# A change to a kernel

A Trainium2 kernel in Tile for eight cores. Each change is traced through the code before it is run; then its result is given, and at the end why.

## The inputs

From the reference program:

~~~python
D_MODEL = 1024
BATCH = 1
SEQ = 256
DEPTH = 2
GRID_W = 64
CTX_LEN = 256
D_FF = 2816
CONV_WIDTH = 31
CONV_PAD = (CONV_WIDTH - 1) // 2
N_Q_HEADS = 16
N_KV_HEADS = 4
HEAD_DIM = 64
WINDOW = 128
BLOCK = 128
ROPE_BASE = 10000.0
NORM_EPS = 1e-6
N_MOD = 9
N_CONV_LAYERS = (DEPTH + 1) // 2
N_ATTN_LAYERS = DEPTH // 2
Q_DIM = N_Q_HEADS * HEAD_DIM
KV_DIM = N_KV_HEADS * HEAD_DIM
kernel_name = "hybrid_conv_swa_macaron_prefix_trunk"
_drawn_inputs = setup_float32
def setup_float32(seed: int = 0) -> dict:
    key = jax.random.key(0)
    ks = jax.random.split(key, 32)
    f32 = jnp.float32
    def nrm(k, shape, s):
        return jax.random.normal(k, shape, f32) * s
    D, F = D_MODEL, D_FF
    NC, NA = N_CONV_LAYERS, N_ATTN_LAYERS
    return {
        "x": nrm(ks[0], (BATCH, SEQ, D), 1.0),
        "c": nrm(ks[1], (BATCH, D), 1.0),
        "ctx": nrm(ks[2], (BATCH, CTX_LEN, D), 1.0),
        "c_ctx": nrm(ks[3], (D,), 1.0),
        "norm_g": 1.0 + nrm(ks[4], (DEPTH, 3, D), 0.05),
        "ada_w": nrm(ks[5], (DEPTH, D, N_MOD * D), D ** -0.5),
        "ada_b": nrm(ks[6], (DEPTH, N_MOD * D), 0.02),
        "ffn1_wi": nrm(ks[7], (DEPTH, D, 2 * F), D ** -0.5),
        "ffn1_wo": nrm(ks[8], (DEPTH, F, D), F ** -0.5),
        "ffn2_wi": nrm(ks[9], (DEPTH, D, 2 * F), D ** -0.5),
        "ffn2_wo": nrm(ks[10], (DEPTH, F, D), F ** -0.5),
        "conv_pw1_w": nrm(ks[11], (NC, D, 2 * D), D ** -0.5),
        "conv_pw1_b": nrm(ks[12], (NC, 2 * D), 0.02),
        "conv_dw_w": nrm(ks[13], (NC, CONV_WIDTH, D), CONV_WIDTH ** -0.5),
        "conv_dw_b": nrm(ks[14], (NC, D), 0.02),
        "conv_ln_g": 1.0 + nrm(ks[15], (NC, D), 0.05),
        "conv_ln_b": nrm(ks[16], (NC, D), 0.02),
        "conv_pw2_w": nrm(ks[17], (NC, D, D), D ** -0.5),
        "conv_pw2_b": nrm(ks[18], (NC, D), 0.02),
        "attn_w_qkv": nrm(ks[19], (NA, D, Q_DIM + 2 * KV_DIM), D ** -0.5),
        "attn_w_o": nrm(ks[20], (NA, Q_DIM, D), Q_DIM ** -0.5),
        "attn_sink": nrm(ks[21], (NA, N_Q_HEADS), 1.0),
        "final_g": 1.0 + nrm(ks[22], (D,), 0.05),
    }
def setup_float32(seed=0):
    import zlib
    import numpy as np
    out = dict(_drawn_inputs(seed))
    spreads = {}
    factors = {'conv_pw1_b': 8.0,
     'conv_dw_b': 5.915,
     'conv_ln_g': 2.692,
     'conv_ln_b': 7.995,
     'conv_pw2_b': 4.608,
     'attn_sink': 24.715}
    for name, (base, spread) in spreads.items():
        noise = np.random.default_rng([zlib.crc32(name.encode()), seed]).standard_normal(out[name].shape)
        drawn = base * np.exp(spread * noise) if base else spread * noise
        out[name] = __import__('jax').numpy.asarray(drawn.astype(out[name].dtype))
    for name, factor in factors.items():
        out[name] = (out[name] * factor).astype(out[name].dtype)
    return out
def setup_inputs():
    return {k: jnp.asarray(v).astype(jnp.bfloat16) for k, v in setup_float32(0).items()}
~~~

## The kernel

This version passes the check below.

~~~python
import numpy as np
import ml_dtypes
import concourse.bass as bass
from concourse import mybir
BF = mybir.dt.bfloat16
F32 = mybir.dt.float32
AF = mybir.ActivationFunctionType
ALU = mybir.AluOpType
AX = mybir.AxisListType
D = 1024
EPS = 1e-6
WARM = 0.0
KT = [128, 128, 96]
FO = [0, 128, 256]
def input_shard_spec():
    all8 = ("core_a", "core_b", "hbm")
    return {
        "c": (None, all8),
        "c_ctx": (all8,),
        "ada_w": (None, all8, None),
        "ffn1_wo": (None, all8, None),
        "ffn2_wo": (None, all8, None),
        "conv_dw_w": (None, None, all8),
        "conv_dw_b": (None, all8),
        "attn_w_o": (None, all8, None),
        "attn_sink": (None, all8),
    }
def _consts():
    bf = ml_dtypes.bfloat16
    ident = np.eye(128, dtype=np.float32)
    ones = np.ones((128, 128), np.float32)
    mean = np.full((128, 128), 1.0 / D, np.float32)
    perm = np.zeros((128, 128), np.float32)
    for hd in range(2):
        for a in range(2):
            for f in range(16):
                lo = hd * 64 + a * 32 + f
                hi = lo + 16
                perm[hi, lo] = -1.0
                perm[lo, hi] = 1.0
    sel = np.zeros((128, 128), np.float32)
    permk = np.zeros((128, 128), np.float32)
    for o in range(128):
        sel[o % 64, o] = 1.0
        permk[0:64, o] = perm[0:64, o % 64]
    i = np.arange(128)[:, None]
    j = np.arange(128)[None, :]
    m0 = np.where(j > i, -1e30, 0.0).astype(np.float32)
    m1 = np.where(j < i, -1e30, 0.0).astype(np.float32)
    cb = np.concatenate([ident, ones, mean, perm, m0, m1, sel, permk], axis=1).astype(bf)
    pos = np.arange(256)
    row, col = pos // 64, pos % 64
    inv = (np.float32(10000.0) ** (-np.arange(16, dtype=np.float32) / 16)).astype(np.float32)
    C = np.zeros((128, 256), np.float32)
    S = np.zeros((128, 256), np.float32)
    for p in range(128):
        d = p % 64
        a, f = d // 32, d % 16
        ang = ((row if a == 0 else col).astype(np.float32) * inv[f]).astype(np.float32)
        C[p] = np.cos(ang)
        S[p] = np.sin(ang)
    return cb, np.concatenate([C, S], axis=1)
class Sched:
    def __init__(self, tok):
        self.free = dict(pe=0.0, v=0.0, a=0.0, g=0.0, dma=0.0, sp=0.0)
        self.tok = dict(tok)
        self.flags = {}
        self.threads = []
        self.tl = 0.0
        self.last = None
        self.warm = None
        self.n = 0
    def spawn(self, gen, prio, at=None):
        cond = next(gen, None)
        if cond is not None:
            self.n += 1
            self.threads.append([gen, prio, self.tl if at is None else at, cond, self.n])
    def set(self, name, at=None):
        self.flags[name] = self.tl if at is None else at
    def op(self, eng, occ, lat=None):
        start = self.tl
        if self.last is not None and self.last != eng:
            start += 0.18 if self.last == "pe" else 0.1
        start = max(start, self.free[eng])
        self.free[eng] = start + occ
        self.tl = start + (occ if lat is None else lat)
        self.last = eng
    def run(self):
        while self.threads:
            best = None
            elig = []
            for th in self.threads:
                eng, tk, needs = th[3]
                if tk is not None and self.tok[tk] <= 0:
                    continue
                t = max(th[2], self.free[eng])
                ok = True
                for f in needs:
                    if f not in self.flags:
                        ok = False
                        break
                    t = max(t, self.flags[f])
                if ok:
                    elig.append((t, th))
                    best = t if best is None else min(best, t)
            if best is None:
                raise RuntimeError("stuck: " + str([th[3] for th in self.threads]))
            t, th = min((e for e in elig if e[0] <= best + 0.05), key=lambda e: (e[1][1], e[0], e[1][4]))
            eng, tk, _ = th[3]
            if tk is not None:
                self.tok[tk] -= 1
            if eng == "pe" and self.warm is not None:
                self.warm(t - self.free["pe"])
            self.tl = t
            self.last = None
            cond = next(th[0], None)
            if cond is None:
                self.threads.remove(th)
            else:
                th[2], th[3] = self.tl, cond
def _n(ap):
    n = 1
    for d in list(ap.shape)[1:]:
        n *= int(d)
    return n
class Eng:
    def __init__(self, S, eng, tag):
        self._s, self._e, self._t = S, eng, tag
    def __getattr__(self, name):
        f = getattr(self._e, name)
        S, tag = self._s, self._t
        def call(*a, **k):
            o = k.get("out", a[0] if a else None)
            if name == "tensor_reduce":
                o = k["in_"]
            n = _n(o)
            if tag == "v":
                S.op("v", 0.06 + n * 1.05e-3, 0.16 + n * 1.05e-3)
            elif tag == "a":
                S.op("a", 0.07 + n * 0.8e-3, 0.17 + n * 0.8e-3)
            elif tag == "g":
                S.op("g", 0.1 + n * 2e-3, 0.2 + n * 2e-3)
            elif tag == "pe":
                S.op("pe", 0.06)
            return f(*a, **k)
        return call
def kernel(tc, ins, outs):
    nc = tc.nc
    out = outs[0]
    cb_np, rope_np = _consts()
    cb_d = nc.inline_tensor(cb_np, name="const_bf")
    rope_d = nc.inline_tensor(rope_np, name="const_rope")
    pid = nc.sync.partition_id()
    ET = mybir.EngineType
    I32 = mybir.dt.int32
    from contextlib import ExitStack
    with ExitStack() as es:
        P = es.enter_context(tc.sbuf_pool(name="P", bufs=1))
        W2 = es.enter_context(tc.sbuf_pool(name="W2", bufs=2))
        PG = es.enter_context(tc.psum_pool(name="PG", bufs=3))
        PY = es.enter_context(tc.psum_pool(name="PY", bufs=2))
        PS = es.enter_context(tc.psum_pool(name="PS", bufs=2))
        PD = es.enter_context(tc.psum_pool(name="PD", bufs=1))
        S = Sched(dict(g=3, y=2, s=2))
        V, A, G, SP = Eng(S, nc.vector, "v"), Eng(S, nc.scalar, "a"), Eng(S, nc.gpsimd, "g"), nc.sync
        TR = Eng(S, nc.tensor, "pe")
        last_mm = [None]
        def mm(o, lhsT, rhs, start, stop):
            i = nc.tensor.matmul(o, lhsT=lhsT, rhs=rhs, start=start, stop=stop)
            S.op("pe", max(0.028, _n(rhs) * 0.419e-3))
            last_mm[0] = i
            return i
        def load(o, i_, kb, gate=True, eng=None):
            d = (eng or SP).dma_start(out=o, in_=i_)
            S.op("sp", 0.36)
            t = max(S.tl + 1.0, S.free["dma"]) + kb * 2.95e-3
            S.free["dma"] = t
            if gate and last_mm[0] is not None:
                tc.add_manual_dep(
                    d.ins, last_mm[0].ins.name,
                    mybir.DependencyInfo(mybir.DependencyClass.Sync, mybir.DependencyReason.DATA),
                    reason="load gate")
            return t + 0.9
        def give(tk):
            S.tok[tk] += 1
        cb = P.tile([128, 1024], BF, name="cb")
        ident, ones, mean_w, perm = (cb[:, i * 128:(i + 1) * 128] for i in range(4))
        masks = [cb[:, 512:640], cb[:, 640:768]]
        sel, permk = cb[:, 768:896], cb[:, 896:1024]
        rope = P.tile([128, 512], F32, name="rope")
        vrows = P.tile([48, 128], BF, name="vrows")
        wrows = P.tile([66, 128], BF, name="wrows")
        brows = P.tile([72, 2, 128], BF, name="brows")
        ccol = P.tile([128, 2], BF, name="ccol")
        csil = P.tile([128, 2], BF, name="csil")
        xrow = P.tile([64, 1024], BF, name="xrow")
        sinkb = P.tile([128, 2], BF, name="sinkb")
        sinkf = P.tile([128, 2], F32, name="sinkf")
        ada = P.tile([128, 9216], BF, name="ada")
        wi = [P.tile([128, 8, 704], BF, name=f"wi{i}") for i in range(3)]
        wi.append(wi[0])
        wo = [P.tile([128, 3, 1024], BF, name=f"wo{i}") for i in range(3)]
        wo.append(wo[0])
        pw1 = P.tile([128, 8, 256], BF, name="pw1")
        pw2 = P.tile([128, 8, 1024], BF, name="pw2")
        wqk = P.tile([128, 8, 256], BF, name="wqk")
        wao = P.tile([128, 1024], BF, name="wao")
        hbuf = [P.tile([128, 8, 8, 32], BF, name=f"hbuf{s}") for s in range(2)]
        rbuf = [P.tile([128, 8, 256], BF, name=f"rbuf{s}") for s in range(2)]
        ysb = [P.tile([128, 8, 8, 32], BF, name=f"ysb{s}") for s in range(2)]
        cbuf = [P.tile([128, 8, 32], BF, name=f"cbuf{s}") for s in range(2)]
        ub = [P.tile([128, 8, 32], BF, name=f"ub{s}") for s in range(2)]
        hs = [P.tile([128, 256], BF, name=f"hs{s}") for s in range(2)]
        adar = [P.tile([128, 8, n * 2], F32, name=f"adar{i}") for i, n in enumerate((16, 24, 32, 72))]
        obuf = P.tile([128, 8, 256], BF, name="obuf")
        xr = [ysb[s][:].rearrange("p a b c -> p (a b c)").rearrange("p (t d) -> p t d", t=2) for s in range(2)]
        PT = P.tile([128, 2, 4, 256], BF, name="PT")
        SP.dma_start(out=ccol[:, 0:1], in_=ins["c"][0:1, :].rearrange("a p -> p a"))
        nc.scalar.dma_start(out=ccol[:, 1:2], in_=ins["c_ctx"].rearrange("(p a) -> p a", a=1))
        S.free["sp"] = 0.4
        S.set("c", 2.2)
        def rows(n_, i):
            return ins[n_][i].rearrange("(k p) f -> p k f", p=128)
        def wi_piece(i, part):
            src = rows("ffn1_wi" if i % 2 == 0 else "ffn2_wi", i // 2)
            off = pid * 352 + (2816 if part % 2 else 0)
            c0 = 352 * (part % 2)
            k0 = 4 * (part // 2)
            return (wi[i][:, k0:k0 + 4, c0:c0 + 352], src[:, k0:k0 + 4, bass.ds(off, 352)], 360)
        def wo_piece(i, part):
            src = ins["ffn1_wo" if i % 2 == 0 else "ffn2_wo"][i // 2]
            if part < 2:
                return (wo[i][:, part, :], src[part * 128:(part + 1) * 128, :], 256)
            return (wo[i][0:96, 2, :], src[256:352, :], 192)
        def ada_piece(l, c0):
            return (ada[:, c0:c0 + 1024], ins["ada_w"][l, :, c0:c0 + 1024], 256)
        def own(n_):
            return ins[n_][0, bass.ds(pid * 32, 32), :]
        items = [
            ("ada00", (), ada_piece(0, 0)),
            ("ada0", (), ada_piece(0, 1024)),
            ("cb0", (), (cb[:, 0:256], cb_d[:, 0:256], 64)),
            ("x00", (), (xr[0][:, 0, :], ins["x"][0, 0:128, :], 256)),
            ("x01", (), (xr[0][:, 1, :], ins["x"][0, 128:256, :], 256)),
            ("vr", (), (vrows[0:48, :], ins["norm_g"].rearrange("l i (k p) -> (l i k) p", p=128), 12)),
            ("br", (), (brows[:], ins["ada_b"].rearrange("l (t p) -> t l p", p=128), 36)),
        ]
        items += [(f"wi0{p_}", (), wi_piece(0, p_)) for p_ in range(4)]
        items += [(f"x1{t}", (), (xr[1][:, t, :], ins["ctx"][0, t * 128:(t + 1) * 128, :], 256)) for t in range(2)]
        items += [(f"ada{c + 1}", (), ada_piece(0, 2048 + c * 1024)) for c in range(3)]
        items += [(f"wo0{p_}", (), wo_piece(0, p_)) for p_ in range(3)]
        items += [("xo0", (), (xrow[0:32, :], own("x"), 64)),
                  ("xo1", (), (xrow[32:64, :], own("ctx"), 64)),
                  ("pb0", (), (wrows[64:65, :], ins["conv_pw1_b"][0:1, bass.ds(pid * 128, 128)], 8)),
                  ("pb1", (), (wrows[65:66, :], ins["conv_pw1_b"][0:1, bass.ds(pid * 128 + 1024, 128)], 8))]
        items += [(f"ada{c + 4}", (), ada_piece(0, 5120 + c * 1024)) for c in range(4)]
        p1 = rows("conv_pw1_w", 0)
        items += [("pw10", (), (pw1[:, :, 0:128], p1[:, :, bass.ds(pid * 128, 128)], 512)),
                  ("pw11", (), (pw1[:, :, 128:256], p1[:, :, bass.ds(pid * 128 + 1024, 128)], 512))]
        p2 = rows("conv_pw2_w", 0)
        items += [(f"pw2{c}", (), (pw2[:, c, :], p2[:, c, :], 256)) for c in range(8)]
        items += [(f"wi1{p_}", (), wi_piece(1, p_)) for p_ in range(4)]
        items += [(f"wo1{p_}", (), wo_piece(1, p_)) for p_ in range(3)]
        items += [(f"adb{c}", ("ada_l0_done",), ada_piece(1, c * 1024)) for c in range(9)]
        items += [(f"wi2{p_}", (), wi_piece(2, p_)) for p_ in range(4)]
        items += [(f"wo2{p_}", (), wo_piece(2, p_)) for p_ in range(3)]
        qkv = rows("attn_w_qkv", 0)
        half = pid // 2
        items += [("wq", (), (wqk[:, :, 0:128], qkv[:, :, bass.ds(pid * 128, 128)], 512)),
                  ("wk", (), (wqk[:, :, 128:192], qkv[:, :, bass.ds(half * 64 + 1024, 64)], 256)),
                  ("wv", (), (wqk[:, :, 192:256], qkv[:, :, bass.ds(half * 64 + 1280, 64)], 256)),
                  ("rope", (), (rope[:], rope_d[:, :], 256)),
                  ("sink", (), (sinkb[:], ins["attn_sink"][0:1, :].to_broadcast([128, 2]), 8)),
                  ("wao", (), (wao[:], ins["attn_w_o"][0], 256))]
        items += [(f"wi3{p_}", ("f00_gu", "f01_gu"), wi_piece(3, p_)) for p_ in range(4)]
        items += [(f"wo3{p_}", ("f00_wo", "f01_wo"), wo_piece(3, p_)) for p_ in range(3)]
        def loader():
            n = 0
            for name, needs, (o, i_, kb) in items:
                yield ("sp", None, needs)
                S.tl = max(S.tl, S.free["dma"] - (1.5 if n < 24 else 0.2))
                S.set(name, load(o, i_, kb, gate=n >= 12))
                n += 1
        for n_, r0 in (("conv_ln_g", 0), ("conv_ln_b", 8), ("conv_pw2_b", 16)):
            nc.gpsimd.dma_start(out=wrows[r0:r0 + 8, :], in_=ins[n_][0].rearrange("(k p) -> k p", p=128))
        nc.gpsimd.dma_start(out=wrows[24:32, :], in_=ins["final_g"].rearrange("(k p) -> k p", p=128))
        nc.gpsimd.dma_start(out=wrows[32:63, :], in_=ins["conv_dw_w"][0])
        nc.gpsimd.dma_start(out=wrows[63:64, :], in_=ins["conv_dw_b"][:, :])
        nc.gpsimd.dma_start(out=cb[:, 256:], in_=cb_d[:, 256:])
        vec = P.tile([128, 192], F32, name="vec")
        wec = P.tile([128, 66], F32, name="wec")
        gn32 = vec[:, 0:48]
        fg32 = P.tile([128, 8], F32, name="fg32")
        hb = P.tile([128, 2], F32, name="hb")
        wdw = P.tile([128, 31], BF, name="wdw")
        dwd = P.tile([128, 31, 128], BF, name="dwd")
        xs = [P.tile([128, 8, 32], F32, name=f"xs{s}") for s in range(2)]
        mod = [P.tile([128, 72, 2], F32, name=f"mod{l}") for l in range(2)]
        Am = [[P.tile([128, 8, 2], F32, name=f"A{l}{i}") for i in range(3)] for l in range(2)]
        Gm = [[P.tile([128, 8, 2], F32, name=f"G{l}{i}") for i in range(3)] for l in range(2)]
        gb = P.tile([128, 8, 2], F32, name="gb")
        act_t = [P.tile([128, 3, 256], BF, name=f"act{s}") for s in range(2)]
        upad = [P.tile([128, 286], BF, name=f"upad{s}") for s in range(2)]
        qT = [P.tile([128, 256], BF, name=f"qT{h}") for h in range(2)]
        kT = P.tile([128, 512], BF, name="kT")
        vsb = P.tile([128, 4, 2, 128], BF, name="vsb")
        epsr = P.tile([128, 64], BF, name="epsr")
        nc.vector.memset(epsr[:], 0.0)
        for col, val in ((0, D * EPS), (32, EPS)):
            rem = np.float32(val)
            for row in range(3):
                part = np.float32(ml_dtypes.bfloat16(rem))
                nc.vector.memset(epsr[row * 32:row * 32 + 1, col:col + 32], float(part))
                rem = np.float32(rem - part)
        for s in range(2):
            nc.gpsimd.memset(upad[s][:], 0.0)
        nc.gpsimd.memset(qT[0][64:128, :], 0.0)
        nc.gpsimd.memset(qT[1][0:64, :], 0.0)
        nc.gpsimd.memset(vsb[:], 0.0)
        junk = PD.tile([128, 512], F32, name="junk")
        def warm(gap):
            if "x00" not in S.flags or gap < 0.5:
                return
            for _ in range(int(gap * WARM / 0.214)):
                nc.tensor.matmul(junk[:], lhsT=ident, rhs=hs[0][:].unsqueeze(1).to_broadcast([128, 2, 256]), start=True, stop=True)
        S.warm = None
        shared = hbuf + rbuf + cbuf + adar + [obuf]
        cc = es.enter_context(tc.collective(
            replica_groups=[list(range(8))], shared_outs=[t[:] for t in shared], sems=32))
        semi = [0]
        def bcast(dst, src, acq, kb, repeat=None, rearrange=None):
            sem = cc.sems[semi[0]]
            semi[0] += 1
            inc = cc.remote_dma_broadcast_einops(dst, src, remote_sem=sem, repeat=repeat, rearrange=rearrange)
            cc.wait_inc(sem, inc, acquire=[acq])
            S.op("g", 0.15)
            t = max(S.tl + 0.1, S.free["dma"]) + 0.1 + kb * 2.75e-3
            S.free["dma"] = t
            S.tl = t + 0.85
            S.last = None
        def ada_vec(l, t0, t1, idx, needs, flag, outs_, step=72):
            n = t1 - t0
            yield ("pe", "s", needs)
            ps = PS.tile([128, 512], F32, name="adaps", tag="s")
            for t in range(t0, t1):
                if t > t0 and (t - t0) % step == 0:
                    yield ("pe", None, ())
                mm(ps[:, (t - t0) * 2:(t - t0) * 2 + 2], ada[:, t * 128:(t + 1) * 128], csil[:], True, True)
            part = P.tile([128, n * 2], F32, name=f"adapart{idx}")
            yield ("v", None, ())
            V.tensor_copy(out=part[:], in_=ps[:, 0:n * 2])
            give("s")
            if idx == 2:
                S.set("ada_l0_done")
            yield ("g", None, ())
            bcast(adar[idx][:], part[:], adar[idx][:], n * 8, repeat="R p f -> S p R f")
            yield ("v", None, ("vec",))
            dst = mod[l][:, t0:t1, :]
            V.tensor_reduce(out=dst.rearrange("p t s -> p (t s)"),
                            in_=adar[idx][:].rearrange("p r c -> p c r"), axis=AX.X, op=ALU.add)
            yield ("v", None, ())
            b = vec[:, 48 + l * 72 + t0:48 + l * 72 + t1].unsqueeze(2).to_broadcast([128, n, 2])
            V.tensor_tensor(out=dst, in0=dst, in1=b, op=ALU.add)
            for kind, i in outs_:
                if kind == "A":
                    g = gn32[:, (l * 3 + i) * 8:(l * 3 + i) * 8 + 8].unsqueeze(2).to_broadcast([128, 8, 2])
                    sc = mod[l][:, (3 * i + 1) * 8:(3 * i + 2) * 8, :]
                    V.scalar_tensor_tensor(out=Am[l][i][:], in0=sc, scalar=1.0, in1=g, op0=ALU.add, op1=ALU.mult)
                else:
                    gt = mod[l][:, (3 * i + 2) * 8:(3 * i + 3) * 8, :]
                    V.tensor_scalar(out=Gm[l][i][:], in0=gt, scalar1=(1.0 if i == 1 else 0.5), scalar2=None, op0=ALU.mult)
                S.set(f"{kind}{l}{i}")
            S.set(flag)
        def ada_thread():
            yield from ada_vec(0, 0, 16, 0, ("ada00", "ada0", "csil"), "m0", [("A", 0)])
            yield from ada_vec(0, 16, 40, 1, ("ada1", "ada2", "ada3"), "m1", [("G", 0), ("A", 1)])
            yield from ada_vec(0, 40, 72, 2, ("ada4", "ada5", "ada6", "ada7"), "m2", [("G", 1), ("A", 2), ("G", 2)], 16)
            yield ("v", None, ("wec",))
            V.tensor_tensor(out=gb[:], in0=Gm[0][1][:], in1=wec[:, 16:24].unsqueeze(2).to_broadcast([128, 8, 2]), op=ALU.mult)
            S.set("gb")
            yield from ada_vec(1, 0, 72, 3, tuple(f"adb{c}" for c in range(9)), "m3",
                               [("A", 0), ("G", 0), ("A", 1), ("G", 1), ("A", 2), ("G", 2)], 16)
        def csil_thread():
            yield ("a", None, ("c",))
            S.tl += 1.3
            A.activation(csil[:], ccol[:], AF.Silu)
            S.set("csil")
        def vec_thread():
            yield ("pe", "s", ("vr", "br", "cb0"))
            vp = PS.tile([128, 512], BF, name="vp", tag="s")
            TR.transpose(vp[:, 0:48], vrows[:], ident[0:48, 0:48])
            for l in range(2):
                TR.transpose(vp[:, 48 + l * 72:120 + l * 72], brows[:, l, :], ident[0:72, 0:72])
            yield ("v", None, ())
            V.tensor_scalar(out=gn32, in0=vp[:, 0:48], scalar1=32.0, scalar2=None, op0=ALU.mult)
            V.tensor_copy(out=vec[:, 48:192], in_=vp[:, 48:192])
            give("s")
            S.set("vec")
            yield ("pe", "s", ("xo0", "xo1"))
            xp = PS.tile([128, 8, 64], BF, name="xp", tag="s")
            for k in range(8):
                TR.transpose(xp[:, k, :], xrow[:, k * 128:(k + 1) * 128], ident[0:64, 0:64])
            for s in range(2):
                yield ("v", None, ())
                V.tensor_copy(out=xs[s][:], in_=xp[:, :, s * 32:(s + 1) * 32])
                S.set(f"xs{s}")
            give("s")
            yield ("pe", "s", ("pb0", "pb1"))
            vp = PS.tile([128, 512], BF, name="vp2", tag="s")
            TR.transpose(vp[:, 0:66], wrows[:], ident[0:66, 0:66])
            yield ("v", None, ())
            V.tensor_copy(out=wec[:], in_=vp[:, 0:66])
            give("s")
            V.tensor_copy(out=wdw[:], in_=wec[:, 32:63])
            V.tensor_scalar(out=fg32[:], in0=wec[:, 24:32], scalar1=32.0, scalar2=None, op0=ALU.mult)
            V.tensor_scalar(out=hb[:], in0=wec[:, 64:66], scalar1=0.5, scalar2=None, op0=ALU.mult)
            S.set("wec")
            for a in range(0, 31, 5):
                b = min(a + 5, 31)
                yield ("v", None, ())
                V.tensor_tensor(out=dwd[:, a:b, :], in0=ident.unsqueeze(1).to_broadcast([128, b - a, 128]),
                                in1=wdw[:, a:b].unsqueeze(2).to_broadcast([128, b - a, 128]), op=ALU.mult)
            S.set("dwd")
        def rsqrt(src, tag, w=32):
            y = W2.tile([128, w], F32, name="ry", tag="ry" + tag)
            t = W2.tile([128, w], F32, name="rt", tag="rt" + tag)
            V.tensor_scalar(out=t[:].bitcast(I32), in0=src.bitcast(I32), scalar1=1, scalar2=None, op0=ALU.logical_shift_right)
            V.tensor_scalar(out=y[:].bitcast(I32), in0=t[:].bitcast(I32), scalar1=-1.0, scalar2=float(0x5F3759DF), op0=ALU.mult, op1=ALU.add)
            for _ in range(2):
                yield ("v", None, ())
                V.scalar_tensor_tensor(out=t[:], in0=y[:], scalar=-0.5, in1=y[:], op0=ALU.mult, op1=ALU.mult)
                V.tensor_tensor(out=t[:], in0=t[:], in1=src, op=ALU.mult)
                V.scalar_tensor_tensor(out=y[:], in0=t[:], scalar=1.5, in1=y[:], op0=ALU.add, op1=ALU.mult)
            return y
        def spread(k, step=2):
            return k % step == 0
        def first(s):
            ss = P.tile([128, 2], F32, name=f"ss{s}")
            jk = PT[:].rearrange("p a b c -> p (a b c)")[:, 0:1024]
            for t in range(2):
                yield ("a", None, (f"x{s}{t}",))
                A.activation(jk, xr[s][:, t, :], AF.Square, accum_out=ss[:, t:t + 1])
            yield ("v", None, ())
            V.tensor_scalar(out=ss[:], in0=ss[:], scalar1=float(D * EPS), scalar2=None, op0=ALU.add)
            rs = yield from rsqrt(ss[:], f"f{s}", 2)
            for t in range(2):
                V.tensor_scalar(out=xr[s][:, t, :], in0=xr[s][:, t, :], scalar1=rs[:, t:t + 1], scalar2=None, op0=ALU.mult)
            tk, pool = ("g", PG) if s == 0 else ("y", PY)
            pss = []
            for k0 in (0, 4):
                yield ("pe", tk, ("cb0",))
                ps = pool.tile([128, 4, 256], BF, name="xt", tag=tk)
                for k in range(4):
                    for t in range(2):
                        TR.transpose(ps[:, k, t * 128:(t + 1) * 128], xr[s][:, t, (k0 + k) * 128:(k0 + k + 1) * 128], ident)
                pss.append(ps)
            at = S.tl
            for k in range(8):
                S.tl = at
                yield ("a" if k % 2 == 0 else "v", None, ("A00",))
                iv = pss[k // 4][:, k % 4, :].rearrange("p (r f) -> p r f", r=8)
                o = hbuf[s][:, :, k, :]
                if k % 2 == 0:
                    A.activation(o, iv, AF.Identity, scale=Am[0][0][:, k, s:s + 1], bias=mod[0][:, k, s:s + 1])
                else:
                    V.tensor_scalar(out=o, in0=iv, scalar1=Am[0][0][:, k, s:s + 1], scalar2=mod[0][:, k, s:s + 1], op0=ALU.mult, op1=ALU.add)
                if k % 4 == 3:
                    give(tk)
        def norm(s, l, i, final=False):
            x = xs[s]
            sq = W2.tile([128, 8, 32], BF, name="sq", tag=f"sq{s}")
            at = S.tl
            A.activation(sq[:], x[:], AF.Square)
            xa = W2.tile([128, 8, 32], F32, name="xa", tag=f"xa{s}")
            fl = f"xa{S.n}_{s}{l}{i}{final}"
            def side():
                yield ("g", None, ("wec",) if final else (f"A{l}{i}",))
                a = fg32[:] if final else Am[l][i][:, :, s]
                G.tensor_tensor(out=xa[:], in0=x[:], in1=a.unsqueeze(2).to_broadcast([128, 8, 32]), op=ALU.mult)
                S.set(fl)
            S.spawn(side(), -2, at)
            yield ("pe", "s", ())
            ps = PS.tile([128, 512], F32, name="ssps", tag="s")
            for k in range(8):
                mm(ps[:, 0:32], ones, sq[:, k, :], k == 0, False)
            mm(ps[:, 0:32], ones, epsr[:, 0:32], False, True)
            yield ("v", None, ())
            rs = yield from rsqrt(ps[:, 0:32], f"n{s}")
            give("s")
            yield ("v", None, (fl,))
            rb = rs[:].unsqueeze(1).to_broadcast([128, 8, 32])
            hv = hs[s][:].rearrange("p (k f) -> p k f", k=8)
            if final:
                V.tensor_tensor(out=hv, in0=xa[:], in1=rb, op=ALU.mult)
                return
            V.tensor_tensor(out=xa[:], in0=xa[:], in1=rb, op=ALU.mult)
            sh = mod[l][:, (3 * i) * 8:(3 * i + 1) * 8, s].unsqueeze(2).to_broadcast([128, 8, 32])
            V.tensor_tensor(out=hv, in0=xa[:], in1=sh, op=ALU.add)
            yield ("g", None, ())
            bcast(hbuf[s][:].rearrange("p r k f -> p r (k f)"), hs[s][:], hbuf[s][:], 512,
                  repeat="R p f -> S p R f")
        def htok(s, k):
            return hbuf[s][:, :, k, :]
        uid = [0]
        def new():
            uid[0] += 1
            return f"_{uid[0]}"
        def evac_y(s, l, i, m0, py, fls):
            left = [2]
            def one(m):
                yield ("a" if m % 2 == 0 else "v", None, (f"G{l}{i}",))
                o = ysb[s][:, :, m, :]
                iv = py[:, m % 2, :].rearrange("p (s f) -> p s f", s=8)
                g = Gm[l][i][:, m, s:s + 1]
                if m % 2 == 0:
                    A.activation(o, iv, AF.Copy, scale=g)
                else:
                    V.tensor_scalar(out=o, in0=iv, scalar1=g, scalar2=None, op0=ALU.mult)
                left[0] -= 1
                if left[0] == 0:
                    give("y")
                S.set(fls[m])
            for m in (m0, m0 + 1):
                S.spawn(one(m), -2)
        def send_y(s, fls):
            yield ("g", None, tuple(fls))
            bcast(rbuf[s][:], ysb[s][:].rearrange("p s m f -> p s (m f)"), rbuf[s][:], 512,
                  rearrange="R p S f -> S p R f")
        def ffn(s, w, l, i):
            act = act_t[s]
            need = tuple(f"wi{w}{p_}" for p_ in range(4))
            afl = [new() for _ in range(3)]
            for t in range(3):
                M = KT[t]
                sgf = new()
                sg = W2.tile([128, 256], F32, name="sg", tag=f"sg{s}")
                for u in range(2):
                    yield ("pe", "g", need)
                    ps = PG.tile([128, 256], F32, name="gu", tag="g")
                    for k in range(8):
                        mm(ps[0:M, :], wi[w][:, k, u * 352 + FO[t]:u * 352 + FO[t] + M], htok(s, k), k == 0, k == 7)
                    def ev(u=u, ps=ps, M=M, t=t, sg=sg, sgf=sgf):
                        if u == 0:
                            yield ("a", None, ())
                            A.activation(sg[0:M, :], ps[0:M, :], AF.Silu)
                            S.set(sgf)
                        else:
                            yield ("v", None, (sgf,))
                            V.tensor_tensor(out=act[0:M, t, :], in0=sg[0:M, :], in1=ps[0:M, :], op=ALU.mult)
                            S.set(afl[t])
                        give("g")
                    S.spawn(ev(), -2)
            S.set(f"f{w}{s}_gu")
            fls = [new() for _ in range(8)]
            need = tuple(f"wo{w}{p_}" for p_ in range(3))
            tiles = {}
            def part(m, ts):
                py = tiles[m - m % 2]
                for t in ts:
                    mm(py[:, m % 2, :], wo[w][0:KT[t], t, m * 128:(m + 1) * 128], act[0:KT[t], t, :], t == 0, t == 2)
            for m0 in (0, 2):
                yield ("pe", "y", need + (afl[0], afl[1]))
                tiles[m0] = PY.tile([128, 2, 256], F32, name="py", tag="y")
                part(m0, (0, 1))
            for m0 in (0, 2):
                yield ("pe", None, (afl[2],))
                part(m0, (2,))
                part(m0 + 1, (0, 1, 2))
                evac_y(s, l, i, m0, tiles[m0], fls)
            for m0 in (4, 6):
                yield ("pe", "y", ())
                tiles[m0] = PY.tile([128, 2, 256], F32, name="py", tag="y")
                part(m0, (0, 1, 2))
                part(m0 + 1, (0, 1, 2))
                evac_y(s, l, i, m0, tiles[m0], fls)
            S.set(f"f{w}{s}_wo")
            yield from send_y(s, fls)
        def post(s, l, i, final=False):
            yield ("pe", "s", (f"xs{s}",))
            ps = PS.tile([128, 512], F32, name="rps", tag="s")
            for r in range(8):
                mm(ps[:, 0:256], ident, rbuf[s][:, r, :], r == 0, r == 7)
            yield ("v", None, ())
            V.tensor_tensor(out=xs[s][:].rearrange("p k f -> p (k f)"), in0=xs[s][:].rearrange("p k f -> p (k f)"),
                            in1=ps[:, 0:256], op=ALU.add)
            give("s")
            yield ("a", None, ())
            yield from norm(s, l, i, final)
        def conv(s):
            pss = {}
            thf = new()
            th = W2.tile([128, 256], F32, name="th", tag="th")
            for u in (1, 0):
                yield ("pe", "g", ("pw10", "pw11"))
                pss[u] = PG.tile([128, 256], F32, name="pu", tag="g")
                for k in range(8):
                    mm(pss[u][:], pw1[:, k, u * 128:(u + 1) * 128], htok(s, k), k == 0, k == 7)
                if u == 1:
                    def ev():
                        yield ("a", None, ("wec",))
                        A.activation(th[:], pss[1][:], AF.Tanh, scale=0.5, bias=hb[:, 1:2])
                        give("g")
                        S.set(thf)
                    S.spawn(ev(), -2)
            yield ("v", None, ("wec",))
            u5 = W2.tile([128, 256], F32, name="u5", tag="u5")
            V.tensor_scalar(out=u5[:], in0=pss[0][:], scalar1=0.5, scalar2=hb[:, 0:1], op0=ALU.mult, op1=ALU.add)
            give("g")
            yield ("v", None, (thf,))
            V.scalar_tensor_tensor(out=upad[s][:, 15:271], in0=th[:], scalar=1.0, in1=u5[:], op0=ALU.add, op1=ALU.mult)
            yield ("pe", "y", ("dwd",))
            pd = PY.tile([128, 2, 256], F32, name="pd", tag="y")
            for k in range(31):
                if k % 8 == 0 and k:
                    yield ("pe", None, ())
                mm(pd[:, 0, :], dwd[:, k, :], upad[s][:, k:k + 256], k == 0, k == 30)
            yield ("a", None, ())
            A.activation(ub[s][:], pd[:, 0, :].rearrange("p (s f) -> p s f", s=8), AF.Identity, bias=wec[:, 63:64])
            give("y")
            yield ("g", None, ())
            bcast(cbuf[s][:], ub[s][:], cbuf[s][:], 64, rearrange="R p S f -> S p R f")
            yield ("pe", "s", ())
            pm = PS.tile([128, 512], F32, name="pm", tag="s")
            for k in range(8):
                mm(pm[:, 0:32], mean_w, cbuf[s][:, k, :], k == 0, k == 7)
            yield ("v", None, ())
            xc = W2.tile([128, 8, 32], F32, name="xc", tag="xc")
            V.tensor_tensor(out=xc[:], in0=cbuf[s][:], in1=pm[:, 0:32].unsqueeze(1).to_broadcast([128, 8, 32]), op=ALU.subtract)
            give("s")
            at = S.tl
            sq = W2.tile([128, 8, 32], BF, name="sqc", tag="sqc")
            yield ("a", None, ())
            A.activation(sq[:], xc[:], AF.Square)
            xg = W2.tile([128, 8, 32], F32, name="xg", tag="xg")
            xgf, xbf = new(), new()
            def side():
                yield ("g", None, ())
                G.tensor_tensor(out=xg[:], in0=xc[:], in1=wec[:, 0:8].unsqueeze(2).to_broadcast([128, 8, 32]), op=ALU.mult)
                S.set(xgf)
                yield ("g", None, ("gb",))
                G.tensor_tensor(out=xs[s][:], in0=xs[s][:], in1=gb[:, :, s].unsqueeze(2).to_broadcast([128, 8, 32]), op=ALU.add)
                S.set(xbf)
            S.spawn(side(), -2, at)
            yield ("pe", "s", ())
            pv = PS.tile([128, 512], F32, name="pv", tag="s")
            for k in range(8):
                mm(pv[:, 0:32], mean_w, sq[:, k, :], k == 0, False)
            mm(pv[:, 0:32], ones, epsr[:, 32:64], False, True)
            yield ("v", None, ())
            rs = yield from rsqrt(pv[:, 0:32], f"n{s}")
            give("s")
            yield ("v", None, (xgf,))
            V.tensor_tensor(out=xg[:], in0=xg[:], in1=rs[:].unsqueeze(1).to_broadcast([128, 8, 32]), op=ALU.mult)
            V.tensor_tensor(out=xg[:], in0=xg[:], in1=wec[:, 8:16].unsqueeze(2).to_broadcast([128, 8, 32]), op=ALU.add)
            yield ("a", None, ())
            z = W2.tile([128, 8, 32], BF, name="z", tag="z")
            A.activation(z[:], xg[:], AF.Silu)
            yield ("pe", "y", tuple(f"pw2{c}" for c in range(8)))
            py = PY.tile([128, 2, 256], F32, name="pw2p", tag="y")
            for m in range(8):
                if m == 4:
                    yield ("pe", None, ())
                for k in range(8):
                    mm(py[:, 0, m * 32:(m + 1) * 32], pw2[:, k, m * 128:(m + 1) * 128], z[:, k, :], k == 0, k == 7)
            yield ("v", None, ("G01", xbf))
            t = W2.tile([128, 8, 32], F32, name="tg", tag="tg")
            V.tensor_tensor(out=t[:], in0=py[:, 0, :].rearrange("p (m f) -> p m f", m=8),
                            in1=Gm[0][1][:, :, s].unsqueeze(2).to_broadcast([128, 8, 32]), op=ALU.mult)
            give("y")
            V.tensor_tensor(out=xs[s][:], in0=xs[s][:], in1=t[:], op=ALU.add)
            yield ("a", None, ("A02",))
            yield from norm(s, 0, 2)
        def kv(s):
            yield ("pe", "g", ("wk", "wv"))
            ps = PG.tile([128, 256], F32, name="prj", tag="g")
            for k in range(8):
                mm(ps[:], wqk[:, k, 128:256], htok(s, k), k == 0, k == 7)
            yield ("a", None, ())
            kvb = P.tile([128, 256], BF, name=f"kvb{s}")
            A.activation(kvb[:], ps[:], AF.Copy)
            give("g")
            yield ("pe", "g", ())
            pk = PG.tile([128, 2, 256], F32, name="pk", tag="g")
            mm(pk[:, 0, :], sel, kvb[:], True, True)
            if s == 0:
                mm(pk[:, 1, :], permk, kvb[:], True, True)
            at = S.tl
            def vals():
                yield ("pe", "s", ())
                pt = PS.tile([128, 2, 128], BF, name="ptv", tag="s")
                for h in range(2):
                    TR.transpose(pt[:, h, :], kvb[:, h * 128:(h + 1) * 128], ident)
                yield ("a", None, ())
                for hd in range(2):
                    A.activation(vsb[:, 2 * s:2 * s + 2, hd, hd * 64:(hd + 1) * 64], pt[:, :, 64:128], AF.Copy)
                give("s")
                S.set(f"v{s}")
            if s == 0:
                S.spawn(vals(), -1, at)
                yield ("v", None, ("rope",))
                t3 = P.tile([128, 256], F32, name="rt3")
                t4 = P.tile([128, 256], F32, name="rt4")
                V.tensor_tensor(out=t3[:], in0=pk[:, 0, :], in1=rope[:, 0:256], op=ALU.mult)
                V.tensor_tensor(out=t4[:], in0=pk[:, 1, :], in1=rope[:, 256:512], op=ALU.mult)
                give("g")
                yield ("v", None, ())
                V.tensor_tensor(out=kT[:, 0:256], in0=t3[:], in1=t4[:], op=ALU.add)
            else:
                yield ("a", None, ())
                A.activation(kT[:, 256:512], pk[:, 0, :], AF.Copy)
                give("g")
                S.spawn(vals(), 3, at + 1.5)
            S.set(f"k{s}")
        def q_lat():
            yield ("pe", "g", ("wq",))
            ps = PG.tile([128, 256], F32, name="prjq", tag="g")
            for k in range(8):
                mm(ps[:], wqk[:, k, 0:128], htok(0, k), k == 0, k == 7)
            yield ("a", None, ())
            qb = P.tile([128, 256], BF, name="qb")
            A.activation(qb[:], ps[:], AF.Copy, scale=0.125)
            give("g")
            yield ("pe", "g", ())
            pq = PG.tile([128, 256], F32, name="pq", tag="g")
            mm(pq[:], perm, qb[:], True, True)
            yield ("v", None, ("rope",))
            t1 = P.tile([128, 256], F32, name="rt1")
            t2 = P.tile([128, 256], F32, name="rt2")
            V.tensor_tensor(out=t2[:], in0=pq[:], in1=rope[:, 256:512], op=ALU.mult)
            give("g")
            V.tensor_tensor(out=t1[:], in0=qb[:], in1=rope[:, 0:256], op=ALU.mult)
            yield ("v", None, ())
            for h in range(2):
                V.tensor_tensor(out=qT[h][h * 64:(h + 1) * 64, :], in0=t1[h * 64:(h + 1) * 64, :],
                                in1=t2[h * 64:(h + 1) * 64, :], op=ALU.add)
            S.set("q")
        oT = P.tile([128, 256], BF, name="oT")
        def attn():
            at = S.tl
            S.spawn(q_lat(), -1, at)
            S.spawn(kv(0), -1, at)
            mxl = P.tile([128, 2, 2, 2], F32, name="mxl")
            mx = P.tile([128, 2, 2], F32, name="mx")
            ng = P.tile([128, 2, 2], F32, name="ng")
            sd = P.tile([128, 2, 2], F32, name="sd")
            den = P.tile([128, 2, 2], F32, name="den")
            es_ = P.tile([128, 2, 2], F32, name="es_")
            yield ("v", None, ("sink",))
            V.tensor_copy(out=sinkf[:], in_=sinkb[:])
            scs, Pm = {}, {}
            yield ("pe", None, ("k0", "q"))
            for q in range(2):
                for h in range(2):
                    yield ("pe", "y" if q == 0 else "g", ())
                    sc = (PY if q == 0 else PG).tile([128, 512], F32, name=f"sc{q}", tag="y" if q == 0 else "g")
                    blk = 128 * (1 - q)
                    mm(sc[:, 0:256], qT[h][:, q * 128:(q + 1) * 128], kT[:, 0:256], True, False)
                    mm(sc[:, blk:blk + 128], ident, masks[q], False, True)
                    scs[q, h] = sc
                    def rmax(q=q, h=h, sc=sc):
                        yield ("v", None, ())
                        V.tensor_reduce(out=mxl[:, q, h, 0:1], in_=sc[:, 0:256], axis=AX.X, op=ALU.max)
                        S.set(f"mxl{q}{h}")
                    S.spawn(rmax(), -1)
            def preload():
                yield ("a", None, ("f21_wo", "k0"))
                A.activation(es_[:, 0, 0:1], sinkf[:, 0:1], AF.Exp, scale=0.0)
                S.tl += 1.3
                S.free["a"] += 1.3
            S.spawn(preload(), 0)
            yield ("pe", None, ("k1",))
            for q in range(2):
                yield ("pe", None, (f"mxl{q}0", f"mxl{q}1"))
                for h in range(2):
                    mm(scs[q, h][:, 256:512], qT[h][:, q * 128:(q + 1) * 128], kT[:, 256:512], True, True)
                at = S.tl
                def soft(q=q):
                    for h in range(2):
                        yield ("v", None, ())
                        V.tensor_reduce(out=mxl[:, q, h, 1:2], in_=scs[q, h][:, 256:512], axis=AX.X, op=ALU.max)
                    V.tensor_tensor(out=mx[:, q, :], in0=mxl[:, q, :, 0], in1=mxl[:, q, :, 1], op=ALU.max)
                    V.tensor_tensor(out=mx[:, q, :], in0=mx[:, q, :], in1=sinkf[:], op=ALU.max)
                    V.tensor_scalar(out=ng[:, q, :], in0=mx[:, q, :], scalar1=-1.0, scalar2=None, op0=ALU.mult)
                    at2 = S.tl
                    sfl = new()
                    def sinkexp():
                        yield ("v", None, ())
                        V.tensor_tensor(out=sd[:, q, :], in0=sinkf[:], in1=mx[:, q, :], op=ALU.subtract)
                        yield ("a", None, ())
                        A.activation(es_[:, q, :], sd[:, q, :], AF.Exp)
                        S.set(sfl)
                    S.spawn(sinkexp(), 0, at2)
                    for h in range(2):
                        yield ("a", None, ())
                        pm = P.tile([128, 512], BF, name=f"pm{q}{h}")
                        A.activation(pm[:], scs[q, h][:], AF.Exp, bias=ng[:, q, h:h + 1], accum_out=den[:, q, h:h + 1])
                        give("y" if q == 0 else "g")
                        Pm[q, h] = pm
                    yield ("v", None, (sfl,))
                    V.tensor_tensor(out=den[:, q, :], in0=den[:, q, :], in1=es_[:, q, :], op=ALU.add)
                    V.reciprocal(out=den[:, q, :], in_=den[:, q, :])
                    for h in range(2):
                        yield ("v", None, ())
                        pm = Pm[q, h]
                        V.tensor_scalar(out=pm[:], in0=pm[:], scalar1=den[:, q, h:h + 1], scalar2=None, op0=ALU.mult)
                        def tr(h=h, pm=pm):
                            yield ("pe", "s", ())
                            pt = PS.tile([128, 4, 128], BF, name="pt", tag="s")
                            for kt in range(4):
                                TR.transpose(pt[:, kt, :], pm[:, kt * 128:(kt + 1) * 128], ident)
                            yield ("a" if h == 0 else "v", None, ())
                            if h == 0:
                                A.activation(PT[:, h, :, q * 128:(q + 1) * 128], pt[:], AF.Copy)
                            else:
                                V.tensor_copy(out=PT[:, h, :, q * 128:(q + 1) * 128], in_=pt[:])
                            give("s")
                            S.set(f"PT{q}{h}")
                        S.spawn(tr(), -1)
                S.spawn(soft(), -1, at)
            po = None
            for q in range(2):
                yield ("pe", "g", (f"PT{q}0", f"PT{q}1", "v0", "v1"))
                po = PG.tile([128, 256], F32, name="po", tag="g")
                n = 0
                for h in range(2):
                    for kt in range(4):
                        mm(po[:, 0:128], vsb[:, kt, h, :], PT[:, h, kt, q * 128:(q + 1) * 128], n == 0, n == 7)
                        n += 1
                yield ("v", None, ())
                V.tensor_copy(out=oT[:, q * 128:(q + 1) * 128], in_=po[:, 0:128])
                give("g")
            fls = [new() for _ in range(8)]
            for m0 in range(0, 8, 2):
                yield ("pe", "y", ("wao",))
                py = PY.tile([128, 2, 256], F32, name="pyo", tag="y")
                for m in (m0, m0 + 1):
                    mm(py[:, m % 2, :], wao[:, m * 128:(m + 1) * 128], oT[:], True, True)
                evac_y(0, 1, 1, m0, py, fls)
            yield from send_y(0, fls)
        def preload_silu():
            A.activation(es2[:], sinkf[:, 0:1], AF.Silu)
        es2 = P.tile([128, 1], F32, name="es2")
        def lat():
            yield from first(0)
            yield from ffn(0, 0, 0, 0)
            yield from hi(post(0, 0, 1), 0)
            yield from conv(0)
            yield from ffn(0, 1, 0, 2)
            yield from post(0, 1, 0)
            yield from ffn(0, 2, 1, 0)
            yield from post(0, 1, 1)
            yield from attn()
            yield ("a", None, ())
            preload_silu()
            yield from post(0, 1, 2)
            yield from ffn(0, 3, 1, 2)
            yield from post(0, 1, 2, True)
            yield ("pe", "g", ())
            pf = PG.tile([128, 256], BF, name="pf", tag="g")
            hv = hs[0][:].rearrange("p (k f) -> p k f", k=8)
            for k in range(8):
                q = k // 2
                TR.transpose(pf[q * 32:(q + 1) * 32, (k % 2) * 128:(k % 2 + 1) * 128], hv[:, k, :], ident)
            ob = P.tile([128, 256], BF, name="ob")
            V.tensor_copy(out=ob[:], in_=pf[:])
            bcast(obuf[:], ob[:], obuf[:], 512, repeat="R p f -> S p R f")
            od = out[0].rearrange("(r f) (q c) -> q f r c", r=8, q=4)
            for q in range(4):
                (SP if q % 2 == 0 else nc.scalar).dma_start(out=od[q], in_=obuf[q * 32:(q + 1) * 32, :, :])
        def hi(g, s):
            yield from g
        def ctx():
            yield from first(1)
            yield from ffn(1, 0, 0, 0)
            yield from post(1, 0, 1)
            yield from conv(1)
            yield from ffn(1, 1, 0, 2)
            yield from post(1, 1, 0)
            yield from ffn(1, 2, 1, 0)
            yield from post(1, 1, 1)
            yield from kv(1)
        es.enter_context(tc.manual_schedule(engines={ET.PE, ET.Activation, ET.DVE, ET.Pool, ET.SP}))
        S.spawn(loader(), -3, 0.4)
        S.spawn(csil_thread(), -3, 0.0)
        S.spawn(ada_thread(), -1, 0.0)
        S.spawn(vec_thread(), 0.5, 0.0)
        S.spawn(lat(), 0, 0.0)
        S.spawn(ctx(), 1, 0.0)
        S.warm = warm if WARM > 0 else None
        S.run()
~~~

## The check

Each version is built for the chip and then run in the instruction-level simulator with its race detector on. The run must end, and the outputs must be finite and agree with the reference within bounds. A version can fail by a data race, a semaphore race, a deadlock, NaN or inf, wrong values, a read of memory that it has not written, or a refusal by the build. The simulator fills memory that was never written with NaN and refuses most reads of bytes that still belong to an earlier tile. Tile gives a tile its slot at its first write; tiles of one tag take their slots in the order in which the code first writes them, while other ready work may be reordered; a deadlock over slots is found when the kernel is built. The race detector takes semaphore waits and drains, with what follows from them, as order. Queue order serves between TensorE's matmuls and transposes, except in the row-tile case below; on another engine it does not order a compute instruction's write after an earlier compute instruction's read, whatever the distance. It also counts as data races, when nothing orders them, two engines on one PSUM bank and 32-partition quadrant, reads included; two matmuls from different row tiles of one tiling mode into one bank and quadrant; and two Pool instructions in which different Q7 cores both read or both write the same 16 partitions, the cores being counted from each operand's start partition. A wait on an engine's compute instruction covers its earlier compute instructions. Most reads of SBUF or PSUM bytes last written under another tensor's name are refused, padding included.

## Change 1, to the kernel above

~~~diff
--- before.py
+++ after.py
@@ -9,7 +9,7 @@
 AX = mybir.AxisListType
 D = 1024
 EPS = 1e-6
-WARM = 0.0
+WARM = 0.5
 KT = [128, 128, 96]
 FO = [0, 128, 256]
 def input_shard_spec():
@@ -317,12 +317,14 @@
         nc.gpsimd.memset(qT[0][64:128, :], 0.0)
         nc.gpsimd.memset(qT[1][0:64, :], 0.0)
         nc.gpsimd.memset(vsb[:], 0.0)
+        zero = P.tile([128, 512], BF, name="zero")
+        nc.gpsimd.memset(zero[:], 0.0)
         junk = PD.tile([128, 512], F32, name="junk")
         def warm(gap):
-            if "x00" not in S.flags or gap < 0.5:
+            if gap < 0.3:
                 return
             for _ in range(int(gap * WARM / 0.214)):
-                nc.tensor.matmul(junk[:], lhsT=ident, rhs=hs[0][:].unsqueeze(1).to_broadcast([128, 2, 256]), start=True, stop=True)
+                nc.tensor.matmul(junk[:], lhsT=zero[:, 0:128], rhs=zero[:], start=True, stop=True)
         S.warm = None
         shared = hbuf + rbuf + cbuf + adar + [obuf]
         cc = es.enter_context(tc.collective(
~~~

### Trace

1. The diff, hunk by hunk.
   - `WARM = 0.0` becomes `0.5`. The only readers are `warm` and `S.warm = warm if WARM > 0 else None`.
   - `zero` is a new [128, 512] BF tile in pool P, with a Pool memset after the `vsb` memset.
   - `warm` drops the `"x00"` test and lowers the threshold to 0.3. It now multiplies `zero[:, 0:128]` by `zero[:]` into `junk`, the PD tile.

2. What does the constant switch on? `run` calls `self.warm(t - self.free["pe"])` just before a thread's PE step. With 0.0 the hook was None, so `junk` was never written and took no slot. It now takes one. A gap of 0.3 gives int(0.70) = 0 matmuls. A gap of 2.2 gives int(5.14) = 5. A gap of 6 gives 14. `t` is at least `free["pe"]`, so the argument is never negative.

3. Does PSUM hold a live `junk`? PG has one tag "g" with 3 slots, PY has "y" with 2, PS has "s" with 2, and PD has 1, which makes 8 banks. The largest tiles, such as [128, 2, 256] F32 and [128, 4, 256] BF, are 2048 bytes, one bank each. `junk` is 512 × 4 = 2048 bytes, also one bank. 8 of 8 fits.

4. Does SBUF hold `zero`? Tiles are rounded up to 32 bytes per partition.
   - P from `cb` to `xrow`, with `sinkb` and `sinkf`: 7296. `ada` 18432, `wi` 33792 and `wo` 18432 bring 77952.
   - `pw1`, `pw2`, `wqk`, `wao` 26624; `hbuf`, `rbuf`, `ysb` 24576; `cbuf`, `ub`, `hs` 3072; `adar` 9216; `obuf` and `PT` 8192. Running total 149632.
   - `vec` to `dwd` 9120; `xs`, `mod`, `Am`, `Gm`, `gb` 4032; `act` to `epsr` 8448; `adapart` and `ss` 1216; the attention tiles, `oT`, `ob` and `es2` 10976. P before the change: 183424.
   - W2 is 10880 per buffer set, 21760 for two. Together 205184, and with 1024 for `zero`, 206208.
   The Trainium skill's SBUF page gives about 208 KiB usable, or 212992. Some 6,600 bytes remain.

5. Are the operands legal? lhsT is [128, 128] bf16 and rhs [128, 512] bf16, both in SBUF. The output is F32 [128, 512]. The TensorE page caps the moving operand at 128×512 and the output at one bank; both sit exactly at the cap. The memset is Pool on SBUF, which is allowed.

6. Are the bytes of `zero` written before the first warm matmul reads them? `nc.gpsimd.memset(zero[:], 0.0)` covers all 512 columns under that name and is traced before `S.run()`. Pool to PE is a tracked read after write, so Tile emits the wait. The old version read `hs[0]`, whose first write is late in `norm`; that read has gone, and so has the read of `ident` that depended on `cb0`. Dropping the `"x00"` test is therefore harmless: no loaded data is read.

7. Can that wait close a cycle? The Pool work before the memset is DMA starts into `wrows` and `cb` plus memsets of `upad`, `qT` and `vsb`, none of which needs PE. The first warm matmul waits only for Pool's opening work. Later ones have nothing left to wait for beyond PE order. The load gate uses `last_mm[0]`, which only `mm` sets, so a gated load names the same matmul as before, only reached later in the PE queue.

8. Do repeated writes of `junk` race? All warm matmuls are on TensorE with K = 128 and M = 128, one row tile, so queue order serves. No other engine touches that bank.

9. Can a warm matmul land inside an open accumulation group and damage it? It can: `part(m0, (0, 1))` is followed by a yield and `part(m0, (2,))` later, and the `conv` loop yields at k = 8, 16 and 24. `start=True` clears bits over the whole bank by the PSUM page, but only the bank that holds the output. That is PD's bank, and two live tiles never share one. Partial sums in "y" and "g" keep their bits. Each `mm` names its own lhsT, so interposed weights do not leak.

10. Does the hook alter the schedule model? `warm` calls `nc.tensor.matmul` directly, without `S.op`, so `free`, `tl`, tokens and flags are untouched. Order among the old instructions is unchanged. Semaphores of `cc` are not touched.

11. Weighing: no fault appeared. The riskiest new access is the TensorE read of `zero` before any load lands, closed by `nc.gpsimd.memset(zero[:], 0.0)` and its tracked wait. The next is `start=True` amid open groups, closed by the separate pool PD. The forecast is a pass, with junk products that nothing reads.

Verdict before the run: it passes the check (chance of passing: 90 in 100).

### Result

The version passed the check.

## Why change 1 passed

A near version read memory that it had not written, or went out of bounds:

~~~text
concourse.bass_interp.WorkerFailure: Worker process crashed during simulation: 2 (exit code 1), 3 (exit code 1), 4 (exit code 1), 5 (exit code 1), 6 (exit code 1), 7 (exit code 1)
Worker 2 raised RuntimeError: Attempt to read data for sbuf tensor hs0_145 (id: 37) accessed memory that's uninitialized
(The other workers' errors are in this exception's `raised`, and on stderr.)
~~~

From that version to this one:

~~~diff
--- before.py
+++ after.py
@@ -318,10 +318,12 @@
         nc.gpsimd.memset(qT[1][0:64, :], 0.0)
         nc.gpsimd.memset(vsb[:], 0.0)
+        zero = P.tile([128, 512], BF, name="zero")
+        nc.gpsimd.memset(zero[:], 0.0)
         junk = PD.tile([128, 512], F32, name="junk")
         def warm(gap):
-            if "x00" not in S.flags or gap < 0.5:
+            if gap < 0.3:
                 return
             for _ in range(int(gap * WARM / 0.214)):
-                nc.tensor.matmul(junk[:], lhsT=ident, rhs=hs[0][:].unsqueeze(1).to_broadcast([128, 2, 256]), start=True, stop=True)
+                nc.tensor.matmul(junk[:], lhsT=zero[:, 0:128], rhs=zero[:], start=True, stop=True)
         S.warm = None
         shared = hbuf + rbuf + cbuf + adar + [obuf]
~~~

The weakest point is the source of the warm matmuls. With `WARM = 0.5`, `S.warm` becomes the hook, and `run` may emit these matmuls before any PE step, even the first, when no load need have landed. They read only `zero`. `nc.gpsimd.memset(zero[:], 0.0)` covers all 512 columns under that name and is traced before `S.run()`, so Tile sees a write followed by a read and makes PE wait for Pool.

The near version differs in just these lines. Its matmul took `rhs=hs[0][:]` behind the guard `"x00" not in S.flags`. That flag says only that the load of the first half of `xr[0]` was traced. The first write of `hs[0]` comes in `norm`, through `hv`, after the first `ffn` and `post`. A read with no earlier writer gets no wait, and the simulator's message names `hs0_145` as uninitialized. In the starting kernel the same line stood unused, because `WARM = 0.0` left the hook None.

The rule comes from the check's text and the message: bytes that a plain matmul reads must have been written, under that tensor's name, before they are read.

The output side holds too: `junk` has PD's one bank, so `start=True` clears no bits in the bank of an open group. The bank-wide clearing is from the Trainium skill's PSUM page.

The trace in hindsight. The forecast was right, and for the real cause. Step 6 decided it: it traced `zero` to its memset and noted that the read of `hs[0]` "has gone". Step 9 closed the other real risk, groups left open across a yield; in this code only "y" holds such groups, since those in "g" are opened and closed between two yields.

The numbers recount: 8 banks; 183424 + 21760 + 1024 = 206208 bytes, leaving about 6,600 of about 208 KiB; gaps of 0.3, 2.2 and 6 give 0, 5 and 14 matmuls.

The result settles the narrow space margin in step 4 and the absence of a wait cycle in step 7, as far as the build and simulator go. Whether the warm matmuls raise the chip's clock was not run.

To carry over. When filler matmuls are switched on at scheduler-chosen moments, check that their operands are written, under that name, before the earliest such moment; a flag for some other tile's load proves nothing. Check also that their output has a PSUM bank apart from every open accumulation group.
